# A change to a kernel

A Trainium2 kernel in raw Bass. Each change is traced through the code before it is run; then its result is given, and at the end why.

## The inputs

From the reference program:

~~~python
D_MODEL = 1024
BATCH = 1
SEQ = 256
DEPTH = 2
N_META = 16
LEAD = 128
HG_WIDTH = 512
HG_HEADS = 4
HG_DK = 128
HG_DV = 128
HG_CHUNK = 64
DA_WIDTH = 512
DA_HEADS = 4
DA_DQK = 64
DA_DV = 128
Q_BLOCK = 128
REL_BUCKETS = 32
REL_MAX_DIST = 128
D_FF_DENSE = 2816
N_EXPERTS = 8
TOP_K = 2
D_FF_EXPERT = 3584
MOE_BLOCK = 128
EPS = 1e-6
NEG = -1e30
LB_MAX = 0.999
MIX_WIDTH = HG_WIDTH + DA_WIDTH
W_IN_COLS = 4 * HG_WIDTH + 2 * (DA_HEADS * 2 * DA_DQK) + DA_HEADS * DA_DV
N_DENSE = (DEPTH + 1) // 2
N_MOE = DEPTH // 2
kernel_name = 'hybrid_hgrn2_diffattn_moe'
_drawn_inputs = setup_inputs
def setup_inputs(seed: int = 0) -> dict:
    key = jax.random.key(seed)
    ks = jax.random.split(key, 20)
    f32 = jnp.float32
    nrm = lambda k, shape, scale: jax.random.normal(k, shape, f32) * scale
    gain = lambda k, shape: 1.0 + 0.02 * jax.random.normal(k, shape, f32)
    return {
        'x': nrm(ks[0], (BATCH, SEQ, D_MODEL), 1.0),
        'meta': nrm(ks[1], (N_META, D_MODEL), 1.0),
        'rel_bias': nrm(ks[2], (REL_BUCKETS, DA_HEADS), 0.5),
        'norm_mix': gain(ks[3], (DEPTH, D_MODEL)),
        'w_in': nrm(ks[4], (DEPTH, D_MODEL, W_IN_COLS), D_MODEL ** -0.5),
        'hg_lb_logits': nrm(ks[5], (DEPTH, HG_WIDTH), 0.5),
        'hg_norm_w': gain(ks[6], (DEPTH, HG_DV)),
        'da_lambda': nrm(ks[7], (DEPTH, 4, DA_DQK), 0.1),
        'da_subln_w': gain(ks[8], (DEPTH, DA_DV)),
        'w_out': nrm(ks[9], (DEPTH, MIX_WIDTH, D_MODEL), MIX_WIDTH ** -0.5),
        'norm_ffn': gain(ks[10], (DEPTH, D_MODEL)),
        'dense_w1': nrm(ks[11], (N_DENSE, D_MODEL, D_FF_DENSE), D_MODEL ** -0.5),
        'dense_w3': nrm(ks[12], (N_DENSE, D_MODEL, D_FF_DENSE), D_MODEL ** -0.5),
        'dense_w2': nrm(ks[13], (N_DENSE, D_FF_DENSE, D_MODEL), D_FF_DENSE ** -0.5),
        'moe_router': nrm(ks[14], (N_MOE, D_MODEL, N_EXPERTS), D_MODEL ** -0.5),
        'moe_w1': nrm(ks[15], (N_MOE, N_EXPERTS, D_MODEL, D_FF_EXPERT), D_MODEL ** -0.5),
        'moe_w3': nrm(ks[16], (N_MOE, N_EXPERTS, D_MODEL, D_FF_EXPERT), D_MODEL ** -0.5),
        'moe_w2': nrm(ks[17], (N_MOE, N_EXPERTS, D_FF_EXPERT, D_MODEL), D_FF_EXPERT ** -0.5),
        'final_norm': gain(ks[18], (D_MODEL,)),
    }
def setup_inputs(seed=0):
    import zlib
    import numpy as np
    out = dict(_drawn_inputs(seed))
    spreads = {}
    factors = {'hg_norm_w': 8.956,
     'final_norm': 24.375,
     'da_subln_w': 3.466,
     'hg_lb_logits': 3.027,
     'norm_ffn': 3.079}
    for name, (base, spread) in spreads.items():
        noise = np.random.default_rng([zlib.crc32(name.encode()), seed]).standard_normal(out[name].shape)
        drawn = base * np.exp(spread * noise) if base else spread * noise
        out[name] = jnp.asarray(drawn.astype(out[name].dtype))
    for name, factor in factors.items():
        out[name] = (out[name] * factor).astype(out[name].dtype)
    return out
~~~

## The kernel

This version passes the check below. Parts that the changes do not touch are left out, as marked.

~~~python
from contextlib import ExitStack
import math
import numpy as np
import concourse.bass as bass
from concourse import mybir
P = 128
D = 1024
DC = D // P
META = 16
SEQ = 256
T = META + SEQ
SEG = [(0, META), (META, P), (META + P, P)]
HEADS = 4
HW = 512
# ... lines 15 to 18 left out
FD = 2816
FC = FD // P
FE = 3584
NE = 8
SL = 512
NS = FE // SL
JC = SL // P
RING = 3
SLOT = 4096
HRING = 14
HSLOT = SLOT // 2
UNIT = 1024
NW = 4
AHEAD = NW - 1
OVER = 3
# ... lines 34 to 60 left out
def general_tasks():
    order = [("vec",), ("rel",)] + [("xT", c) for c in range(DC)]
    for l in (0, 1):
        order.append(("ssq", 2 * l))
        order += [("proj", l, s, j) for s in ORDER1 for j in range(JC)]
        order += [("vt", l, "dv", g) for g in range(3)]
        order += [("proj", l, s, j) for s in ORDER2 for j in range(JC)]
# ... lines 68 to 72 left out
        if l == 0:
            order += [("wo", d) for d in range(DC)]
            order.append(("ssq", 1))
            for i in range(0, FC, JC):
                order += [(k, f) for k in ("g", "u") for f in range(i, min(i + JC, FC))]
# ... lines 78 to 85 left out
def prefix_slots():
    slots = []
    for l in (0, 1):
        slots += [("w_in", (l, s)) for s in ORDER1 + ORDER2]
        slots += [("w_out", (l, half)) for half in (0, 1)]
        if l == 0:
            slots += [(w, i) for i in range(-(-FC // JC)) for w in ("w1", "w3")]
            slots += [("w2", (half, i)) for half in (0, 1) for i in range(3)]
# ... lines 94 to 96 left out
def prefix_units():
# ... lines 98 to 102 left out
    for l in (0, 1):
        for s in ORDER1 + ORDER2:
            units += [(SLOT_OF[("w_in", (l, s))], "cols", j, HW, ("proj", l, s, j)) for j in range(JC)]
        if l == 0:
            units += [(SLOT_OF[("w_out", (0, d // 4))], "cols", d % 4, HW, ("wo", d)) for d in range(DC)]
            for i in range(0, FC, JC):
                n = min(JC, FC - i)
                for k, w in (("g", "w1"), ("u", "w3")):
                    units += [(SLOT_OF[(w, i // JC)], "cols", j, n * P, (k, i + j)) for j in range(n)]
            for half in (0, 1):
                for u in range(FC // 2):
                    units.append((SLOT_OF[("w2", (half, u // 4))], "rows", u % 4, HW,
                                  count() if u < FC // 2 - 1 else ("down", half)))
# ... lines 116 to 121 left out
UNITS, UNITS_COUNTED = prefix_units()
UNIT_OF = {u[4]: n for n, u in enumerate(UNITS)}
LAST_UNIT = {u[0]: n for n, u in enumerate(UNITS)}
def expert_slots():
    order = [("w1", 0), ("w3", 0)]
    for s in range(1, NS):
        order += [("w1", s), ("w3", s), ("w2", s - 1)]
    return order + [("w2", NS - 1)]
EXPERT = expert_slots()
EXPERT_AT = {key: n for n, key in enumerate(EXPERT)}
# ... lines 132 to 137 stand in the diff
def build(nc, A, out):
    with ExitStack() as ctx:
        def sb(name, shape, dt=F32):
            return ctx.enter_context(nc.sbuf_tensor(name, shape, dt))
        def sem(name):
            return ctx.enter_context(nc.semaphore(name))
# ... lines 144 to 163 left out
        W_TILES = HRING // 2 * HSLOT
        W_SPLIT = HRING * HSLOT
        W_HT = W_SPLIT + 2 * NW * UNIT
# ... lines 167 to 169 left out
        W_END = W_BIAS + HEADS * T
        ring = at("ring", 0, [P, HRING * HSLOT])
        tiles = at("tiles", W_TILES, [P, 12 * HEADS * T])
        WH = at("w_hi", W_SPLIT, [P, NW, UNIT], F32R)
        WL = at("w_lo", W_SPLIT + NW * UNIT, [P, NW, UNIT], F32R)
# ... lines 175 to 193 left out
        het_hi = at("expert_hT_hi", W_END + 2 * SL, [P, 2, SL], F32R)
        het_lo = at("expert_hT_lo", W_END + 4 * SL, [P, 2, SL], F32R)
        tabs = at("expert_tables", W_END + 6 * SL, [P, 8 * P + DC * NE])
        scratch = nc.dram_tensor("bias_rows", [HEADS, P, RELW], F32, kind="Internal")
# ... lines 198 to 201 left out
        DQ, DK, DV, HV = heads(0), heads(1), heads(2), heads(3)
        EF, SG, Q, G, K, LF, B, ODA = (heads(i) for i in range(4, 12))
# ... lines 204 to 231 left out
        HTOK, UTOK, UTR, NFW, FNW, YS, JUNK, OUTT = h_tok, u_tok, u_tokT, norm_w, norm_w, y_sb, junk, u_tok
        PH, PG, PT = (tabs[:, 2 * i * P:2 * (i + 1) * P].rearrange("p (t s) -> p t s", t=2) for i in range(3))
        IOTA = tabs[:, 6 * P:7 * P]
        UPPER = tabs[:, 7 * P:8 * P]
        ROUT = tabs[:, 8 * P:8 * P + DC * NE].rearrange("p (c e) -> p c e", c=DC)
# ... lines 237 to 255 left out
        TMPG = cols(208, 8)
        banks = [ctx.enter_context(nc.psum_tensor(f"bank{i}", [P, 512], F32)) for i in range(8)]
        g_full = [sem(f"general_full{i}") for i in range(NGB)]
        g_drained = [sem(f"general_drained{i}") for i in range(NGB)]
        def gbank(task):
            return banks[TURN[task] % NGB]
        def full(eng, task):
            i = TURN[task]
            eng.wait_ge(g_full[i % NGB], i // NGB + 1)
        def drained(eng, task):
            i = TURN[task]
            eng.wait_ge(g_drained[i % NGB], i // NGB + 1)
# ... lines 268 to 270 left out
        half_full = [sem(f"half_slot_full{i}") for i in range(HRING)]
        hi_ready = sem("weights_hi_ready")
        lo_ready = sem("weights_lo_ready")
        unit_done = sem("unit_done")
# ... lines 275 to 283 left out
        def half_slot(g):
            return ring[:, (g % HRING) * HSLOT:(g % HRING + 1) * HSLOT]
        def unit_used(eng, n):
            end = UNITS[n][4]
            if end[0] == "count":
                eng.wait_ge(unit_done, end[1])
            elif end[0] == "down":
                eng.wait_ge(down_full, 4 * end[1] + 4)
            else:
                full(eng, end)
        def unit_source(n):
            slot_n, kind, i, width, _ = UNITS[n]
            if kind == "cols":
# ... lines 297 to 299 left out
        def split(buffer, n, chunks):
            return buffer[:, n % NW, :].rearrange("p (c n) -> p c n", c=chunks)
        def expert_unit_used(eng, n, m):
            kind, s = EXPERT[m // 4]
            if m % 4 < 3:
                eng.wait_ge(unit_done, UNITS_COUNTED + n * COUNTED + 3 * (m // 4) + m % 4 + 1)
            elif kind == "w1":
                eng.wait_ge(G_full[s % 2], n * G_USES[s % 2] + s // 2 + 2)
            elif kind == "w3":
                eng.wait_ge(U_full[s % 2], n * U_USES[s % 2] + s // 2 + 1)
            else:
                eng.wait_ge(down_done, n * NS + s + 1)
        def split_hi(act, n):
            if n >= len(UNITS):
                return
            src, chunks = unit_source(n)
            act.wait_ge(slot_full[UNITS[n][0] % RING], 16 * (UNITS[n][0] // RING + 1))
            if n >= NW:
                unit_used(act, n - NW)
            act.copy(split(WH, n, chunks), src).then_inc(hi_ready, 1)
        def split_lo(dve, n):
            if n >= len(UNITS):
                return
            src, chunks = unit_source(n)
            dve.wait_ge(hi_ready, n + 1)
            dve.tensor_tensor(split(WL, n, chunks), src, split(WH, n, chunks).bitcast(F32),
                              ALU.subtract).then_inc(lo_ready, 1)
# ... lines 327 to 382 left out
        U_full = [sem(f"up_full{i}") for i in (0, 1)]
        scatter_added = [sem(f"scatter_added{i}") for i in (0, 1)]
        col_ready = sem("routing_column_ready")
        het_hi_ready = sem("expert_hT_hi_ready")
        he_ready = sem("expert_h_ready")
# ... lines 388 to 394 stand in the diff
        mix_float = sem("mix_float_ready")
        out_ready = sem("out_ready")
        out_written = sem("out_written")
        dve_step = sem("dve_step")
        act_step = sem("act_step")
        pool_step = sem("pool_step")
        def chain(eng, signal):
            count = [0]
            def link(ins):
                count[0] += 1
                ins.then_inc(signal, 1)
                eng.wait_ge(signal, count[0])
# ... lines 407 to 421 left out
        def _(sp):
            sp.dma_start(XTOK, A["x"][0].rearrange("(t p) d -> p t d", p=P)).then_inc(x_in, 16)
            sp.dma_start(MTOK, A["meta"]).then_inc(x_in, 16)
            for n, (kind, i) in enumerate(PREFIX):
                if n >= RING:
                    sp.wait_ge(lo_ready, LAST_UNIT[n - RING] + 1)
                if kind == "w_in":
                    c0 = PROJ[i[1]] * HW
                    src = w_in[i[0]][:, :, c0:c0 + HW]
                elif kind == "w_out":
                    src = w_out[i[0]][:, :, i[1] * HW:(i[1] + 1) * HW]
                elif kind == "w2":
                    src = d2[:, 8 * i[1]:min(8 * i[1] + 8, FC), i[0] * HW:(i[0] + 1) * HW]
                else:
                    src = (d1 if kind == "w1" else d3)[:, :, i * SL:min((i + 1) * SL, FD)]
                dst = slot(n)[:, 0:src.shape[1] * src.shape[2]].rearrange("p (c n) -> p c n", c=src.shape[1])
                sp.dma_start(dst, src).then_inc(slot_full[n % RING], 16)
            def half_load(m, expert):
                kind, s = EXPERT[m // 2]
                if kind == "w2":
                    c = s * JC + (m % 2) * 2
                    sp.dma_start(half_slot(m).rearrange("p (c n) -> p c n", c=2),
                                 e2[expert, :, c:c + 2, :]).then_inc(half_full[m % HRING], 16)
                else:
                    c = (m % 2) * 4
# ... lines 447 to 456 stand in the diff
                elif m == HRING // 2:
                    sp.wait_ge(mix_ready, 16)
# ... lines 459 to 472 stand in the diff
        @block.tensor
        def _(pe):
            def bank_free(task):
                i = TURN[task]
                if i >= NGB:
# ... lines 478 to 502 left out
            def split_products(out, w_first, pairs, start, stop):
                for k, (wh, wl, xh, xl) in enumerate(pairs):
                    for p, (w, x) in enumerate(((wh, xh), (wh, xl), (wl, xh))):
                        i = pe.matmul(out, *((w, x) if w_first else (x, w)), start=start and k == 0 and p == 0,
                                      stop=stop and k == len(pairs) - 1 and p == 2)
                return i
            def product(task):
                n = UNIT_OF[task]
                wh, wl = split(WH, n, DC), split(WL, n, DC)
                bank_free(task)
                pe.wait_ge(lo_ready, n + 1)
                fin(split_products(gbank(task)[:, 0:T], True,
                                   [(wh[:, c, :], wl[:, c, :], XH[:, c, :], XL[:, c, :]) for c in range(DC)],
# ... lines 516 to 518 left out
            def to_tokens(l, name, src, k):
                for g, (t0, tn) in enumerate(SEG):
                    task = ("vt", l, name, g)
                    bank_free(task)
                    for h in range(HEADS):
                        i = pe.transpose(gbank(task)[0:tn, h * P:(h + 1) * P], src[:, h, t0:t0 + tn], ident[:, :])
# ... lines 525 to 528 left out
            for l in (0, 1):
                sum_squares(2 * l)
                pe.wait_ge(u_ready, DC * (2 * l + 1))
                for s in ORDER1:
                    for j in range(JC):
                        project(l, s, j)
                drained(pe, ("proj", l, "dv", JC - 1))
# ... lines 536 to 582 left out
                drained(pe, ("proj", l, "hv", JC - 1))
# ... lines 584 to 638 left out
                for n, c in enumerate((4, 5, 6, 7, 0, 1, 2, 3)):
                    task = ("ms", l, c)
                    pe.wait_ge(mix_sq, 2 * l + (1 if c >= 4 else 2))
                    src = LF if c >= 4 else DQ
# ... lines 643 to 647 left out
                if l == 0:
# ... lines 649 to 658 left out
                    for half in (0, 1):
                        for u in range(FC // 2):
                            n = UNIT_OF[("down", 1)] - (2 - half) * (FC // 2) + 1 + u
                            wh, wl = split(WH, n, 2), split(WL, n, 2)
                            pe.wait_ge(lo_ready, n + 1)
# ... lines 664 to 672 left out
                            if u < FC // 2 - 1:
                                i.then_inc(unit_done, 1)
# ... lines 675 to 684 left out
            for half in (0, 1):
                for t in (0, 1):
                    bank_free(("wo1", half, t))
                for u in range(DC // 2):
                    n = UNIT_OF[("wo1", 1, 1)] - (2 - half) * (DC // 2) + 1 + u
                    wh, wl = split(WH, n, 2), split(WL, n, 2)
                    pe.wait_ge(lo_ready, n + 1)
                    last = u == DC // 2 - 1
                    for t in (0, 1):
                        task = ("wo1", half, t)
                        r = slice(META + t * P, META + (t + 1) * P)
                        i = split_products(gbank(task)[:, :], False,
                                           [(wh[:, k, :], wl[:, k, :], XH[:, 2 * u + k, r], XL[:, 2 * u + k, r])
# ... lines 698 to 700 left out
                    if not last:
                        i.then_inc(unit_done, 1)
# ... lines 703 to 712 left out
            for t in (0, 1):
# ... lines 714 to 717 left out
                for c in range(DC):
                    i = pe.matmul(gbank(task)[:, 0:NE], UTR[:, c, t * P:(t + 1) * P], ROUT[:, c, :],
# ... lines 720 to 724 left out
            fin(pe.matmul(gbank(task)[:, 0:NE], UPPER, MASK[:, 0, :], start=True, stop=True), task)
            for task, first in ((("rank", 1), UPPER), (("cnt",), ones[:, :])):
                bank_free(task)
                pe.matmul(gbank(task)[:, 0:NE], ones[:, :], MASK[:, 0, :], start=True, stop=False)
                fin(pe.matmul(gbank(task)[:, 0:NE], first, MASK[:, 1, :], start=False, stop=True), task)
# ... lines 730 to 732 left out
            def gather(n, wait_banks):
                pe.wait_ge(p_ready, n + 1)
                for b in (0, 1):
                    if wait_banks:
                        pe.wait_ge(G_free[b], n * G_USES[b])
                    for c in range(4):
                        o = banks[b][:, c * P:(c + 1) * P]
# ... lines 740 to 743 left out
            def expert_block(n):
                def unit_in(key, u):
                    m = 4 * EXPERT_AT[key] + u
                    pe.wait_ge(lo_ready, len(UNITS) + n * BLOCK_UNITS + m + 1)
                    return (split(b, len(UNITS) + m, 1 if key[0] == "w2" else 2) for b in (WH, WL))
                def up(kind, s):
                    b = s % 2
                    bank0, fulls = (0, G_full) if kind == "w1" else (2, U_full)
                    if kind == "w1":
                        pe.wait_ge(G_free[b], n * G_USES[b] + s // 2 + 1)
                    elif s >= 2:
                        pe.wait_ge(he_ready, n * NS + s - 1)
                    else:
                        pe.wait_ge(scatter_added[b], 2 * n + 1)
                    for u in range(4):
                        wh, wl = unit_in((kind, s), u)
                        i = split_products(banks[bank0 + b][:, :], False,
                                           [(wh[:, k, :], wl[:, k, :], xg_hi[:, 2 * u + k, :], xg_lo[:, 2 * u + k, :])
                                            for k in (0, 1)], u == 0, u == 3)
                        i.then_inc(unit_done if u < 3 else fulls[b], 1)
                def turn_h(s):
                    pe.wait_ge(he_ready, n * NS + s + 1)
                    if s > 0:
                        pe.wait_ge(heT_ready, n * NS + s)
# ... lines 768 to 784 stand in the diff
                    if s == 0:
                        pe.wait_ge(pg_ready, n + 1)
                        for t in (0, 1):
                            i = pe.transpose(banks[7][:, t * P:(t + 1) * P], PG[:, t, :], ident[:, :])
                        i.then_inc(pT_full, 1)
                    else:
                        turn_h(s - 1)
# ... lines 792 to 808 stand in the diff
            pe.wait_ge(regs_ready, 1)
            over = pe.value_load(regs[0:1, 0:1], min_val=0, max_val=OVER)
            for j in range(OVER):
                with pe.If(over > j):
                    expert_block(NE + j)
# ... lines 814 to 819 stand in the diff
            act.dma_start(VEC[40:42, :], A["hg_norm_w"]).then_inc(vec_in, 16)
            act.dma_start(VEC[42:44, :], A["da_subln_w"]).then_inc(vec_in, 16)
            act.dma_start(REL[0:32, :], A["rel_bias"]).then_inc(vec_in, 16)
            act.dma_start(ONEHOT, A["buckets"]).then_inc(vec_in, 16)
            act.dma_start(ident[:, :], A["ident"]).then_inc(consts_in, 16)
            act.dma_start(MASKF, A["masks"]).then_inc(consts_in, 16)
            act.dma_start(LAMIN, A["da_lambda"].rearrange("l a d -> (l a d)").partition_broadcast(P)).then_inc(lam_in, 16)
            full(act, ("rel",))
            drain(act.copy(RELROW, gbank(("rel",))[0:HEADS, 0:RELW]), ("rel",))
# ... lines 829 to 851 left out
            def halves(k):
                for c in range(DC):
                    act.wait_ge(uf_ready, DC * k + c + 1)
                    act.copy(XH[:, c, :], UF[:, c, :]).then_inc(xh_ready, 1)
            def copy_proj(l, s, dst):
                for j in range(JC):
                    task = ("proj", l, s, j)
                    split_hi(act, UNIT_OF[task] + AHEAD)
                    full(act, task)
                    drain(act.copy(dst[:, j, :], gbank(task)[:, 0:T]), task)
            def copy_vt(l, name, k):
                for g, (t0, tn) in enumerate(SEG):
                    task = ("vt", l, name, g)
                    full(act, task)
                    drain(act.copy(vtok[0:tn, k, g, :], gbank(task)[0:tn, :]), task)
            units0 = 0
            av0 = 0
            for n in range(AHEAD):
                split_hi(act, n)
            for l in (0, 1):
# ... lines 872 to 913 left out
                for i in range(16):
# ... lines 915 to 918 left out
                    if s != "hf":
                        task = ("proj", l, s, j)
                        full(act, task)
                        drain(act.copy(dsts[s][:, j, :], gbank(task)[:, 0:T]), task)
# ... lines 923 to 926 left out
                    if i == 5:
                        drained(act, ("proj", l, "hf", JC - 1))
# ... lines 929 to 946 left out
                for g in (0, 1):
# ... lines 948 to 950 left out
                    drain(act.copy(KTOK[0:tn, g, :], gbank(task)[0:tn, :]), task)
# ... lines 952 to 958 left out
                for g in segs_out(l):
# ... lines 960 to 962 left out
                    drain(act.copy(OHG[:, :, t0:t0 + tn],
# ... lines 964 to 980 left out
                for h in (4, 5, 6, 7, 0, 1, 2, 3):
                    act.wait_ge(mix_float, 8 * l + (h + 4) % 8 + 1)
                    act.copy(XH[:, h, o0:T], (ODA if h >= 4 else OHG)[:, h % 4, o0:T]).then_inc(mh_ready, 1)
                if l == 0:
                    for c in range(DC):
                        split_hi(act, UNIT_OF[("wo", c)] + AHEAD)
# ... lines 987 to 990 left out
                    def act_high(f):
                        drained(act, ("u", f))
                        act.copy(act_hi[:, f, :], ACTF[:, f % 2, :]).then_inc(ah_ready, 1)
                    for i in range(0, FC, JC):
                        n = min(JC, FC - i)
                        for f in range(i, i + n):
                            split_hi(act, UNIT_OF[("g", f)] + AHEAD)
                            task = ("g", f)
                            full(act, task)
                            drain(act.activation(SGF[:, f % JC, :], gbank(task)[:, 0:T], ACT.Silu), task)
# ... lines 1001 to 1006 stand in the diff
                        act.wait_ge(down_drained, c + 1)
                        act.activation(SQ[:, c, :], hT[:, c, :], ACT.Square).then_inc(sq_ready, 1)
            act.wait_ge(mix_ready, 16)
            for t in (0, 1):
                for g in (0, 1):
                    task = ("hTt", t, g)
                    full(act, task)
                    drain(act.copy(HTOK[:, t, g * 512:(g + 1) * 512], gbank(task)[:, :]), task)
            for u in range(DC):
                split_hi(act, UNIT_OF[("wo1", 1, 1)] - DC + 1 + u + AHEAD)
# ... lines 1017 to 1023 left out
            for t in (0, 1):
                for g in (0, 1):
                    task = ("rT", t, g)
                    full(act, task)
                    drain(act.copy(UTR[:, 4 * g:4 * g + 4, t * P:(t + 1) * P],
                                   gbank(task)[:, :].rearrange("p (c t) -> p c t", c=4)), task)
            act.wait_ge(top_ready, 2)
            act.activation(GATE2[:, :, 1], GATE2[:, :, 1], ACT.Exp).then_inc(gate_exp, 1)
            def gather_high(b, n):
                act.wait_ge(G_full[b], n)
                act.copy(xg_hi[:, 4 * b:4 * b + 4, :], banks[b][:, :].rearrange("p (c s) -> p c s", c=4)
# ... lines 1035 to 1059 stand in the diff
                        high(m + AHEAD)
                        if kind == "w3" and u == 0 and s > 0:
                            turn(s - 1)
                        m += 1
                    if kind == "w1":
                        b = s % 2
                        act.wait_ge(G_full[b], n * G_USES[b] + s // 2 + 2)
                        if s >= 2:
                            act.wait_ge(he_ready, n * NS + s - 1)
                        act.activation(SGE[:, b, :], banks[b][:, :], ACT.Silu).then_inc(G_free[b], 1)
                        if s == 0:
# ... lines 1071 to 1081 stand in the diff
            over = act.value_load(regs[0:1, 0:1], min_val=0, max_val=OVER)
# ... lines 1083 to 1088 stand in the diff
            link(act.activation(RSUM[:, 2:4], RSUM[:, 2:4], ACT.Ln, scale=1.0 / D, bias=eps_t[:, 0:1]))
            act.activation(RSUM[:, 2:4], RSUM[:, 2:4], ACT.Exp, scale=-0.5).then_inc(tok_rstd, 1)
        @block.vector
        def _(dve):
            link = chain(dve, dve_step)
            dve.memset(ones[:, :], 1.0)
# ... lines 1095 to 1104 left out
            dve.tensor_reduce(lamt[:, 0:4], LAMP.rearrange("p (k d) -> p k d", d=64), AX.X, ALU.add).then_inc(lam_ready, 1)
# ... lines 1106 to 1109 left out
            link(dve.tensor_tensor(lbt[:, 1, :], vecT[:, 32:36], vecT[:, 36:40], ALU.subtract))
            dve.tensor_scalar(lbt[:, 1, :], lbt[:, 1, :], -FLOOR, None, ALU.min).then_inc(lam_ready, 1)
            for l in (0, 1):
                e = lamt[:, 4 + 2 * l:6 + 2 * l]
                link(dve.tensor_tensor(lamt[:, 8 + l:9 + l], e[:, 1:2], e[:, 0:1], ALU.subtract))
                link(dve.tensor_scalar(lamt[:, 8 + l:9 + l], lamt[:, 8 + l:9 + l], -lam_init(l), None, ALU.add))
                link(dve.tensor_scalar(subw[:, l:l + 1], vecT[:, 42 + l:43 + l], 1.0 - lam_init(l), None, ALU.mult))
            dve.wait_ge(lam_ready, 4)
            link(dve.tensor_scalar(lbt[:, 1, :], lbt[:, 1, :], 1.0, None, ALU.add))
            link(dve.reciprocal(lbt[:, 1, :], lbt[:, 1, :]))
            link(dve.tensor_scalar(lbt[:, 1, :], lbt[:, 1, :], 0.0, LB_MAX, ALU.max, ALU.min))
            dve.tensor_scalar(omlb[:, 1, :], lbt[:, 1, :], -1.0, 1.0, ALU.mult, ALU.add).then_inc(init_done, 1)
# ... lines 1122 to 1125 left out
            def normed(k, col):
# ... lines 1127 to 1130 left out
                for c in range(DC):
                    dve.wait_ge(xh_ready, DC * k + c + 1)
                    dve.tensor_tensor(XL[:, c, :], UF[:, c, :], XH[:, c, :].bitcast(F32),
                                      ALU.subtract).then_inc(u_ready, 1)
            def softmax_in(l, i):
# ... lines 1136 to 1146 left out
                for c in (0, 1):
                    ins = dve.scalar_tensor_tensor(S2[b][0:qn, c, 0:kn], banks[3 + c][0:qn, 0:kn], 0.125,
                                                   bias[0:qn, h, b0:b0 + kn], ALU.mult, ALU.add)
# ... lines 1150 to 1153 left out
            def softmax_out(l, i):
# ... lines 1155 to 1166 left out
                dve.scalar_tensor_tensor(AA[b][0:qn, 0:kn], S2[b][0:qn, 0, 0:kn], r[:, 0:1], AA[b][0:qn, 0:kn],
                                         ALU.mult, ALU.add).then_inc(a_ready, 1)
            units0 = 0
            lv0 = 0
            for l in (0, 1):
# ... lines 1172 to 1251 left out
                for h in (4, 5, 6, 7, 0, 1, 2, 3):
                    dve.wait_ge(mh_ready, 8 * l + (h + 4) % 8 + 1)
                    dve.tensor_tensor(XL[:, h, o0:T], (ODA if h >= 4 else OHG)[:, h % 4, o0:T],
                                      XH[:, h, o0:T].bitcast(F32), ALU.subtract).then_inc(mix_ready, 1)
                units0 += len(units)
                lv0 += len(levels)
                if l == 0:
                    for d in range(DC):
# ... lines 1260 to 1262 left out
                        drain(dve.tensor_tensor(hT[:, d, :], hT[:, d, :], gbank(task)[:, 0:T], ALU.add), task)
                    drained(dve, ("wo", DC - 1))
                    normed(1, 16)
                    def act_low(f):
                        dve.wait_ge(ah_ready, f + 1)
                        dve.tensor_tensor(act_lo[:, f, :], ACTF[:, f % 2, :], act_hi[:, f, :].bitcast(F32),
                                          ALU.subtract).then_inc(al_ready, 1)
                    for i in range(0, FC, JC):
# ... lines 1271 to 1273 left out
                        for f in range(i, i + n):
# ... lines 1275 to 1280 left out
                            drain(dve.tensor_tensor(ACTF[:, f % 2, :], SGF[:, f % JC, :], gbank(task)[:, 0:T],
                                                    ALU.mult), task)
                            act_low(f)
                    for half in (0, 1):
                        for u in range(FC // 2):
                            split_lo(dve, UNIT_OF[("u", FC - 1)] + 1 + half * (FC // 2) + u + AHEAD)
                        for d in range(4):
                            dve.wait_ge(down_full, 4 * half + d + 1)
                            h = hT[:, 4 * half + d, :]
                            dve.tensor_tensor(h, h, banks[(3 + 4 * half + d) % 8][:, 0:T], ALU.add
                                              ).then_inc(down_drained, 1)
                    dve.wait_ge(down_drained, 8)
            for half in (0, 1):
                for u in range(DC // 2):
                    split_lo(dve, UNIT_OF[("wo1", 1, 1)] - (2 - half) * (DC // 2) + 1 + u + AHEAD)
                for t in (0, 1):
# ... lines 1297 to 1300 left out
                    drain(dve.tensor_tensor(h, h, gbank(task)[:, :], ALU.add), task)
# ... lines 1302 to 1307 left out
            for t in (0, 1):
                task = ("logit", t)
                full(dve, task)
                drain(dve.tensor_copy(LG[:, t, :], gbank(task)[:, 0:NE]), task)
# ... lines 1312 to 1315 left out
                for k in (0, 1):
                    link(dve.tensor_scalar(OH[:, t, k, :], IOTA[:, 0:NE], IDXF[:, t, k:k + 1], None, ALU.is_equal))
                dve.tensor_tensor(MASK[:, t, :], OH[:, t, 0, :], OH[:, t, 1, :], ALU.add).then_inc(mask_ready, 1)
                dve.tensor_tensor(GATE2[:, t, 1:2], MX[:, t, 1:2], MX[:, t, 0:1], ALU.subtract).then_inc(top_ready, 1)
            dve.wait_ge(mask_ready, 2)
            dve.wait_ge(gate_exp, 1)
            link(dve.tensor_scalar(GATE2[:, :, 0], GATE2[:, :, 1], 1.0, None, ALU.add))
# ... lines 1323 to 1325 left out
            for t in (0, 1):
                link(dve.tensor_scalar(TMP8[:, t, :], OH[:, t, 0, :], GATE2[:, t, 0:1], None, ALU.mult))
                link(dve.scalar_tensor_tensor(GX[:, t, 0:NE], OH[:, t, 1, :], GATE2[:, t, 1:2], TMP8[:, t, :],
                                              ALU.mult, ALU.add))
                task = ("rank", t)
                full(dve, task)
                link(dve.tensor_scalar(TMP8[:, t, :], gbank(task)[:, 0:NE], 1.0, None, ALU.add))
                drain(dve.tensor_tensor(TMP8[:, t, :], TMP8[:, t, :], MASK[:, t, :], ALU.mult), task)
                drained(dve, task)
                link(dve.tensor_scalar(RM[:, t, 0:NE], TMP8[:, t, :], -1.0, None, ALU.add))
            full(dve, ("cnt",))
            drain(dve.tensor_scalar(OV, gbank(("cnt",))[:, 0:NE], float(P), None, ALU.is_gt), ("cnt",))
            drained(dve, ("cnt",))
            link(dve.tensor_tensor_scan(CUM, ONE8, OV, 0.0, ALU.mult, ALU.add))
            link(dve.tensor_copy(EID[:, 0:1], CUM[:, 7:8]))
            for j in range(OVER):
                link(dve.tensor_scalar(SEL, CUM, float(j + 1), None, ALU.is_equal))
                link(dve.tensor_tensor(SEL, SEL, OV, ALU.mult))
                link(dve.tensor_tensor(TMPG, SEL, IOTA[:, 0:NE], ALU.mult))
                link(dve.tensor_reduce(EID[:, 1 + j:2 + j], TMPG, AX.X, ALU.add))
                for t in (0, 1):
                    link(dve.tensor_scalar(TMP8[:, t, :], RM[:, t, 0:NE], -float(P), None, ALU.add))
                    link(dve.tensor_tensor(TMP8[:, t, :], TMP8[:, t, :], SEL, ALU.mult))
                    link(dve.tensor_reduce(RM[:, t, NE + j:NE + j + 1], TMP8[:, t, :], AX.X, ALU.add))
# ... lines 1350 to 1355 stand in the diff
                                  xg_hi[:, 4 * b:4 * b + 4, :].bitcast(F32), ALU.subtract).then_inc(G_free[b], 1)
            def onehot(n, step):
                dve.tensor_copy(TMPG[:, 0:2], RM[:, :, n]).then_inc(col_ready, 1)
                dve.wait_ge(col_ready, step)
                for t in (0, 1):
                    ins = dve.tensor_scalar(PH[:, t, :], IOTA, TMPG[:, t:t + 1], None, ALU.is_equal)
                ins.then_inc(p_ready, 1)
            dve.wait_ge(regs_ready, 1)
            onehot(0, 1)
            for b in (0, 1):
                gather_low(b, 0)
            for b in (0, 1):
                dve.memset(TMPG[:, 6 + b:7 + b], 0.0).then_inc(scatter_added[b], 1)
            def expert_block(n):
                dve.wait_ge(p_ready, n + 1)
                dve.tensor_copy(TMPG[:, 4:6], GX[:, :, n]).then_inc(col_ready, 1)
                dve.wait_ge(col_ready, 2 * n + 2)
                for t in (0, 1):
                    ins = dve.tensor_scalar(PG[:, t, :], PH[:, t, :], TMPG[:, 4 + t:5 + t], None, ALU.mult)
                ins.then_inc(pg_ready, 1)
                dve.wait_ge(pg_ready, n + 1)
# ... lines 1377 to 1388 stand in the diff
                                      ALU.subtract).then_inc(heT_ready, 1)
                def product(s):
                    b = s % 2
                    dve.wait_ge(U_full[b], n * U_USES[b] + s // 2 + 1)
                    dve.wait_ge(G_free[b], n * G_USES[b] + s // 2 + 2)
# ... lines 1394 to 1401 stand in the diff
                        low(m + AHEAD)
                        if kind == "w3" and u == 0 and s > 0:
                            turn(s - 1)
                        m += 1
# ... lines 1406 to 1422 stand in the diff
            for j in range(OVER):
                with dve.If(over > j):
                    expert_block(NE + j)
            dve.wait_ge(fnw_in, 16)
            dve.memset(stat[:, 0:1], 0.0).then_inc(tok_sum, 1)
# ... lines 1428 to 1432 left out
        def _(pool):
            link = chain(pool, pool_step)
            pool.wait_ge(init_done, 2)
            for l in (0, 1):
                pool.wait_ge(f_sig, l + 1)
                for h in range(HEADS):
                    ins = pool.tensor_scalar(LF[:, h, :], SG[:, h, :], omlb[:, l, h:h + 1], lbt[:, l, h:h + 1],
                                             ALU.mult, ALU.add)
                ins.then_inc(f_gate, 1)
                full(pool, ("vt", l, "dv", 2))
                drained(pool, ("proj", l, "hq", JC - 1))
# ... lines 1444 to 1448 left out
                for t0, tn in SEG[0:2]:
                    end = B[:, :, t0 + tn - 1:t0 + tn].to_broadcast([P, HEADS, tn])
                    ins = pool.tensor_tensor(KEND[:, :, t0:t0 + tn], end, B[:, :, t0:t0 + tn], ALU.subtract)
                ins.then_inc(kdiff, 1)
                drained(pool, ("proj", l, "hg", JC - 1))
# ... lines 1454 to 1462 left out
                full(pool, ("proj", l, "hv", JC - 1))
# ... lines 1464 to 1466 left out
                def difference(v):
# ... lines 1468 to 1470 left out
                    for half in (0, 1):
                        src = level_part(B, m, half)
                        ref = level_part(B, m, 0)
                        ref = ref[:, :, m - 1:m] if m <= 8 else ref[:, :, :, m - 1:m]
                        ins = pool.tensor_tensor(level_part(DD[v % 2], m, half), src,
                                                 ref.to_broadcast(list(src.shape)), ALU.subtract)
# ... lines 1477 to 1545 left out
~~~

## The check

Each version is built for the chip and then run in the instruction-level simulator with its race detector on. The run must end, and the outputs must be finite and agree with the reference within bounds. A version can fail by a data race, a semaphore race, a deadlock, NaN or inf, wrong values, a read of memory that it has not written, or a refusal by the build. The simulator fills memory that was never written with NaN and refuses most reads of bytes that still belong to an earlier tile.

## Change 1, to the kernel above

~~~diff
--- before.py
+++ after.py
@@ -132,6 +132,7 @@
 BLOCK_HALVES = 2 * len(EXPERT)
 BLOCK_UNITS = 4 * len(EXPERT)
 assert BLOCK_HALVES % HRING == 0 and BLOCK_UNITS % NW == 0
+EARLY = AHEAD // 2 + 1
 COUNTED = 3 * len(EXPERT)
 G_USES = [5, 4]
 U_USES = [6, 5]
@@ -388,7 +389,8 @@
         heT_full = sem("expert_hT_full")
         heT_ready = sem("expert_hT_ready")
         down_done = sem("expert_down_done")
-        y_ready = sem("expert_y_ready")
+        y_half_full = sem("expert_y_half_full")
+        y_ready = [sem(f"expert_y_ready{i}") for i in (0, 1)]
         pT_full = sem("scatter_onehot_full")
         pT_ready = sem("scatter_onehot_ready")
         xg_hi_ready = sem("gathered_hi_ready")
@@ -447,10 +449,14 @@
                     sp.dma_start(half_slot(m).rearrange("p (c n) -> p c n", c=4),
                                  (e1 if kind == "w1" else e3)[expert, :, c:c + 4, s * SL:(s + 1) * SL]
                                  ).then_inc(half_full[m % HRING], 16)
-            def block_load(expert, blk):
-                for m in range(BLOCK_HALVES):
-                    sp.wait_ge(lo_ready, len(UNITS) + blk * BLOCK_UNITS + 2 * (m - HRING) + 2)
-                    half_load(m, expert)
+            def load_when_split(m, expert, blk):
+                sp.wait_ge(lo_ready, len(UNITS) + blk * BLOCK_UNITS + 2 * (m - HRING) + 2)
+                half_load(m, expert)
+            def block_load(expert, blk, after):
+                for m in range(EARLY, BLOCK_HALVES):
+                    load_when_split(m, expert, blk)
+                for m in range(EARLY):
+                    load_when_split(m, after, blk + 1)
             for m in range(BLOCK_HALVES):
                 if m < 2 * RING:
                     sp.wait_ge(lo_ready, LAST_UNIT[len(PREFIX) - RING + m // 2] + 1)
@@ -459,14 +465,17 @@
                 elif m >= HRING:
                     sp.wait_ge(lo_ready, len(UNITS) + 2 * (m - HRING) + 2)
                 half_load(m, 0)
-            with sp.Fori(1, NE) as e:
-                block_load(e, e)
+            for m in range(EARLY):
+                load_when_split(m, 1, 1)
+            with sp.Fori(1, NE - 1) as e:
+                block_load(e, e, e + 1)
             sp.wait_ge(regs_ready, 1)
             over = sp.value_load(regs[0:1, 0:1], min_val=0, max_val=OVER)
             eids = [sp.value_load(regs[0:1, 1 + j:2 + j], min_val=0, max_val=NE - 1) for j in range(OVER)]
+            block_load(NE - 1, NE - 1, eids[0])
             for j in range(OVER):
                 with sp.If(over > j):
-                    block_load(eids[j], NE + j)
+                    block_load(eids[j], NE + j, eids[min(j + 1, OVER - 1)])
             sp.wait_ge(out_ready, 1)
             sp.dma_start(out[0].rearrange("(t p) d -> p t d", p=P), OUTT[:, :, :]).then_inc(out_written, 16)
             sp.wait_ge(out_written, 16)
@@ -768,17 +777,26 @@
                     for j in range(JC):
                         i = pe.transpose(banks[4][:, j * P:(j + 1) * P], HE[:, s % 2, j * P:(j + 1) * P], ident[:, :])
                     i.then_inc(heT_full, 1)
+                def down_part(s, j, half):
+                    wh, wl = unit_in(("w2", s), j)
+                    c = slice(j * P, (j + 1) * P)
+                    d = slice(half * 512, (half + 1) * 512)
+                    return split_products(banks[5 + half][:, :], False,
+                                          [(wh[:, 0, d], wl[:, 0, d], het_hi[:, s % 2, c], het_lo[:, s % 2, c])],
+                                          s == 0 and j == 0, s == NS - 1 and j == JC - 1)
                 def down(s):
                     pe.wait_ge(heT_ready, n * NS + s + 1)
                     for j in range(JC):
-                        wh, wl = unit_in(("w2", s), j)
-                        c = slice(j * P, (j + 1) * P)
-                        for half in (0, 1):
-                            d = slice(half * 512, (half + 1) * 512)
-                            i = split_products(banks[5 + half][:, :], False,
-                                               [(wh[:, 0, d], wl[:, 0, d], het_hi[:, s % 2, c], het_lo[:, s % 2, c])],
-                                               s == 0 and j == 0, s == NS - 1 and j == JC - 1)
-                        i.then_inc(unit_done if j < JC - 1 else down_done, 1)
+                        down_part(s, j, 0)
+                        down_part(s, j, 1).then_inc(unit_done if j < JC - 1 else down_done, 1)
+                def down_last():
+                    s = NS - 1
+                    pe.wait_ge(heT_ready, n * NS + s + 1)
+                    for j in range(JC):
+                        i = down_part(s, j, 0)
+                    i.then_inc(y_half_full, 1)
+                    for j in range(JC):
+                        down_part(s, j, 1).then_inc(unit_done if j < JC - 1 else down_done, 1)
                 pe.wait_ge(G_free[1], n * G_USES[1] + 1)
                 for s in range(NS):
                     up("w1", s)
@@ -792,17 +810,17 @@
                     up("w3", s)
                     if s > 0:
                         down(s - 1)
+                turn_h(NS - 1)
                 gather(n + 1, True)
-                turn_h(NS - 1)
-                down(NS - 1)
+                down_last()
                 pe.wait_ge(pT_ready, n + 1)
-                pe.wait_ge(y_ready, 2 * n + 2)
-                for t in (0, 1):
-                    for half in (0, 1):
-                        if t == 1:
-                            pe.wait_ge(scatter_added[half], 2 * n + 2)
-                        pe.matmul(banks[2 + half][:, :], PT[:, t, :], YS[:, half * 512:(half + 1) * 512],
-                                  start=True, stop=True).then_inc(U_full[half], 1)
+                for half in (0, 1):
+                    pe.wait_ge(y_ready[half], n + 1)
+                    for t in (0, 1):
+                        if half == 1:
+                            pe.wait_ge(scatter_added[t], 2 * n + 2)
+                        pe.matmul(banks[2 + t][:, :], PT[:, t, :], YS[:, half * 512:(half + 1) * 512],
+                                  start=True, stop=True).then_inc(U_full[t], 1)
             gather(0, False)
             with pe.Fori(0, NE) as e:
                 expert_block(e)
@@ -814,6 +832,7 @@
         @block.scalar
         def _(act):
             link = chain(act, act_step)
+            act.preload_act_table_set("natural_log_exp_and_others")
             act.dma_start(VEC[0:16, :], A["norm_mix"].rearrange("l (c p) -> (l c) p", p=P)).then_inc(vec_in, 16)
             act.dma_start(VEC[16:32, :], A["norm_ffn"].rearrange("l (c p) -> (l c) p", p=P)).then_inc(vec_in, 16)
             act.dma_start(VEC[32:40, :], A["hg_lb_logits"].rearrange("l (c p) -> (l c) p", p=P)).then_inc(vec_in, 16)
@@ -1001,6 +1020,7 @@
                         for f in range(i, i + n):
                             split_hi(act, UNIT_OF[("u", f)] + AHEAD)
                             act_high(f)
+                    act.preload_act_table_set("natural_log_exp_and_others")
                     for u in range(FC):
                         split_hi(act, UNIT_OF[("u", FC - 1)] + 1 + u + AHEAD)
                     for c in range(DC):
@@ -1035,25 +1055,30 @@
                          ).then_inc(xg_hi_ready, 1)
             for b in (0, 1):
                 gather_high(b, 1)
+            def high_unit(n, m):
+                half = m // 2
+                if m % 2 == 0:
+                    act.wait_ge(half_full[half % HRING],
+                                n * (16 * BLOCK_HALVES // HRING) + 16 * (half // HRING + 1))
+                if m >= NW:
+                    expert_unit_used(act, n, m - NW)
+                elif type(n) is not int or n > 0:
+                    expert_unit_used(act, n - 1, BLOCK_UNITS + m - NW)
+                else:
+                    unit_used(act, len(UNITS) + m - NW)
+                src = half_slot(half)[:, (m % 2) * UNIT:(m % 2 + 1) * UNIT]
+                act.copy(WH[:, (len(UNITS) + m) % NW, :], src).then_inc(hi_ready, 1)
             def expert_block(n):
                 def high(m):
-                    if m >= BLOCK_UNITS:
-                        return
-                    half = m // 2
-                    if m % 2 == 0:
-                        act.wait_ge(half_full[half % HRING],
-                                    n * (16 * BLOCK_HALVES // HRING) + 16 * (half // HRING + 1))
-                    if m >= NW:
-                        expert_unit_used(act, n, m - NW)
-                    src = half_slot(half)[:, (m % 2) * UNIT:(m % 2 + 1) * UNIT]
-                    act.copy(WH[:, (len(UNITS) + m) % NW, :], src).then_inc(hi_ready, 1)
+                    if m < BLOCK_UNITS:
+                        high_unit(n, m)
+                    else:
+                        high_unit(n + 1, m - BLOCK_UNITS)
                 def turn(s):
                     act.wait_ge(heT_full, n * NS + s + 1)
                     if s >= 2:
                         act.wait_ge(down_done, n * NS + s - 1)
                     act.copy(het_hi[:, s % 2, :], banks[4][:, :]).then_inc(het_hi_ready, 1)
-                for m in range(AHEAD):
-                    high(m)
                 m = 0
                 for kind, s in EXPERT:
                     for u in range(4):
@@ -1071,11 +1096,14 @@
                             act.wait_ge(pT_full, n + 1)
                             act.copy(PT, banks[7][:, 0:2 * P].rearrange("p (t s) -> p t s", t=2)).then_inc(pT_ready, 1)
                     if (kind, s) == ("w2", NS - 2):
+                        turn(NS - 1)
                         for b in (0, 1):
                             gather_high(b, n * G_USES[b] + G_USES[b] + 1)
-                        turn(NS - 1)
-                act.wait_ge(down_done, n * NS + NS)
-                act.copy(YS[:, 0:512], banks[5][:, :]).then_inc(y_ready, 1)
+                        act.wait_ge(y_half_full, n + 1)
+                        act.copy(YS[:, 0:512], banks[5][:, :]).then_inc(y_ready[0], 1)
+            for m in range(AHEAD):
+                high_unit(0, m)
+            act.preload_act_table(ACT.Silu)
             with act.Fori(0, NE) as e:
                 expert_block(e)
             act.wait_ge(regs_ready, 1)
@@ -1083,6 +1111,7 @@
             for j in range(OVER):
                 with act.If(over > j):
                     expert_block(NE + j)
+            act.preload_act_table_set("natural_log_exp_and_others")
             act.wait_ge(tok_sum, 3)
             for t in (0, 1):
                 link(act.activation(JUNK[:, :], HTOK[:, t, :], ACT.Square, accum_out=RSUM[:, 2 + t:3 + t]))
@@ -1350,6 +1379,11 @@
                     link(dve.tensor_tensor(TMP8[:, t, :], GX[:, t, 0:NE], SEL, ALU.mult))
                     link(dve.tensor_reduce(GX[:, t, NE + j:NE + j + 1], TMP8[:, t, :], AX.X, ALU.add))
             dve.tensor_copy(regs[:, 0:4], EID).then_inc(regs_ready, 1)
+            def low_unit(n, m):
+                dve.wait_ge(hi_ready, len(UNITS) + n * BLOCK_UNITS + m + 1)
+                i = (len(UNITS) + m) % NW
+                src = half_slot(m // 2)[:, (m % 2) * UNIT:(m % 2 + 1) * UNIT]
+                dve.tensor_tensor(WL[:, i, :], src, WH[:, i, :].bitcast(F32), ALU.subtract).then_inc(lo_ready, 1)
             def gather_low(b, n):
                 dve.wait_ge(xg_hi_ready, 2 * n + b + 1)
                 dve.tensor_tensor(xg_lo[:, 4 * b:4 * b + 4, :], banks[b][:, :].rearrange("p (c s) -> p c s", c=4),
@@ -1377,12 +1411,7 @@
                 dve.wait_ge(G_full[1], n * G_USES[1] + 1)
                 onehot(n + 1, 2 * n + 3)
                 def low(m):
-                    if m >= BLOCK_UNITS:
-                        return
-                    dve.wait_ge(hi_ready, len(UNITS) + n * BLOCK_UNITS + m + 1)
-                    i = (len(UNITS) + m) % NW
-                    src = half_slot(m // 2)[:, (m % 2) * UNIT:(m % 2 + 1) * UNIT]
-                    dve.tensor_tensor(WL[:, i, :], src, WH[:, i, :].bitcast(F32), ALU.subtract).then_inc(lo_ready, 1)
+                    low_unit(n, m)
                 def turn(s):
                     dve.wait_ge(het_hi_ready, n * NS + s + 1)
                     dve.tensor_tensor(het_lo[:, s % 2, :], banks[4][:, :], het_hi[:, s % 2, :].bitcast(F32),
@@ -1394,8 +1423,6 @@
                     if s >= 2:
                         dve.wait_ge(heT_full, n * NS + s - 1)
                     dve.tensor_tensor(HE[:, b, :], SGE[:, b, :], banks[2 + b][:, :], ALU.mult).then_inc(he_ready, 1)
-                for m in range(AHEAD):
-                    low(m)
                 m = 0
                 for kind, s in EXPERT:
                     for u in range(4):
@@ -1406,17 +1433,19 @@
                     if kind == "w3":
                         product(s)
                     if (kind, s) == ("w2", NS - 2):
+                        turn(NS - 1)
                         for b in (0, 1):
                             gather_low(b, n + 1)
-                        turn(NS - 1)
                 dve.wait_ge(down_done, n * NS + NS)
-                dve.tensor_copy(YS[:, 512:1024], banks[6][:, :]).then_inc(y_ready, 1)
-                for t in (0, 1):
-                    for half in (0, 1):
-                        dve.wait_ge(U_full[half], n * U_USES[half] + (5 if half == 0 else 4) + t)
+                dve.tensor_copy(YS[:, 512:1024], banks[6][:, :]).then_inc(y_ready[1], 1)
+                for half in (0, 1):
+                    for t in (0, 1):
+                        dve.wait_ge(U_full[t], n * U_USES[t] + (5 if t == 0 else 4) + half)
                         h = HTOK[:, t, half * 512:(half + 1) * 512]
-                        dve.tensor_tensor(h, h, banks[2 + half][:, :], ALU.add
-                                          ).then_inc(scatter_added[half], 1)
+                        dve.tensor_tensor(h, h, banks[2 + t][:, :], ALU.add
+                                          ).then_inc(scatter_added[t], 1)
+            for m in range(AHEAD):
+                low_unit(0, m)
             with dve.Fori(0, NE) as e:
                 expert_block(e)
             over = dve.value_load(regs[0:1, 0:1], min_val=0, max_val=OVER)
~~~

### Trace

1. The diff, hunk by hunk.
 - `EARLY = AHEAD // 2 + 1`: a new constant, 2.
 - `y_ready` becomes two semaphores, and `y_half_full` is new.
 - SP: `block_load` starts at half `EARLY` and then loads two halves of the following block. Block 7 is taken out of the loop and placed after `regs_ready`. Touches `ring`, `half_full`.
 - PE: `down_part` and `down_last` (banks 5, 6). `turn_h(NS - 1)` moves before `gather`. The scatter loops swap, so banks 2 and 3 are now chosen by `t`.
 - ACT: four table preloads.
 - ACT: `high_unit` crosses block borders. `turn(NS - 1)` moves before `gather_high`. The copy of bank 5 to `YS` moves and waits on `y_half_full`.
 - DVE: `low_unit` crosses borders. `turn` moves, the `YS` copy signals `y_ready[1]`, and the adds swap loops.

2. Constants. `NS` = 3584/512 = 7 and `JC` = 4. `EXPERT` holds 2 + 6*3 + 1 = 21 entries, so `BLOCK_HALVES` = 42 and `BLOCK_UNITS` = 84. `NW` = 4 and `AHEAD` = 3. The last four entries come from `order += [("w1", s), ("w3", s), ("w2", s - 1)]` at s = 6 and from `[("w2", NS - 1)]`. They are entry 17 w1/6 (units 68..71), entry 18 w3/6 (72..75), entry 19 w2/5 (76..79) and entry 20 w2/6 (80..83).

3. SP loads. Can an early load overwrite a half still in use? For block 1, m = 0, `load_when_split` waits for `lo_ready` >= len(UNITS) + 84 - 26 = len(UNITS) + 58. The slot previously held half 28 of block 0, which is units 56 and 57, so both are split by then. m = 1 waits for 60 and covers units 58, 59. Block 1 then continues with halves 2..41. Every half is loaded once, in slot order. The last trips pass `eids[min(j + 1, OVER - 1)]`, which the value load bounds to 0..7. This closes.

4. SP and `regs_ready`. Could SP wait on a signal that comes too late? `dve.tensor_copy(regs[:, 0:4], EID).then_inc(regs_ready, 1)` stands before DVE's first expert block, and SP needs it only at block 7. It closes.

5. Half arrival. `high_unit(n + 1, 0)` waits for `half_full[0]` at (n+1)*48 + 16. Each slot gets 42/14 = 3 loads of 16 per block, and the early load is the first of block n+1. Units 0, 1, 2 touch halves 0 and 1, which are exactly the `EARLY` two. The count agrees.

6. Buffer reuse in `WH`. `high_unit(n + 1, 0)` overwrites the buffer of unit 80 and calls `expert_unit_used(act, n, 80)`, a wait on `unit_done` for the first of the last three counted units. In `down_last` those increments come from half 1, j = 0..2, after all of half 0. PE matmuls complete in program order, as the Trainium skill's TensorE page states, so the release covers both readings. For e = 0, m = 3, the wait is (e-1)*7 + 7 = 0 on `down_done`. It gives no protection itself, but the earlier `G_full` wait in `gather_high` puts ACT behind PE's later work, after its `wo1` matmuls. This holds.

7. Scatter. U_full[0] receives w3 uses at s = 0, 2, 4, 6 and then two scatters, 6 in all. U_full[1] receives 3 + 2 = 5. DVE waits for 5 + half and 4 + half, which match. The second product into bank 2 + t waits for `scatter_added[t]` >= 2n + 2. The memset gave 1 and the first add of block 0 gives 2. The order holds within each bank.

8. The moved `turn`. PE's `turn_h(6)` now precedes `gather`. ACT runs `turn(6)` after entry 19, on `heT_full` >= 7n + 7, which PE gives without needing the gather. ACT then runs `gather_high`, waiting on the gather that PE issues next. DVE follows in the same order: `turn(6)`, then `gather_low`. No crossing arises here.

9. The moved `YS` copy in ACT. The lines `act.wait_ge(y_half_full, n + 1)` and `act.copy(YS[:, 0:512], banks[5][:, :])` stand at the indent of `turn(NS - 1)`, inside `if (kind, s) == ("w2", NS - 2)`. That test is met at entry 19, not entry 20. Which units has ACT split when it reaches the wait? Each trip issues `high(m + AHEAD)`:
 - first trip of a block, m = 0: unit 3;
 - a middle trip, m = 40: unit 43;
 - entry 19, m = 76..79: units 79, 80, 81, 82.
 Unit 83 is issued at m = 80, the first trip of entry 20, which lies after the wait.

10. What does PE need before `y_half_full`? `down_last` runs `for j in range(JC): i = down_part(s, j, 0)` and only then `i.then_inc(y_half_full, 1)`. `down_part(6, 3, 0)` calls `unit_in(("w2", 6), 3)`, where m = 4*20 + 3 = 83 and the wait is `lo_ready` >= len(UNITS) + n*84 + 84. For n = 0 that is len(UNITS) + 84.

11. Can another instruction supply that count? `lo_ready` is raised by `low_unit`, and unit 83 waits `hi_ready` >= len(UNITS) + 84. The expert increments of `hi_ready` come from `act.copy(WH...)` in `high_unit`, one per unit in order. Units 0..2 are issued before the loop, 3..82 by the trips m = 0..79, making len(UNITS) + 83. DVE at m = 80 therefore waits for a copy that ACT has not reached. ACT's wait is on its own instruction stream, so a later copy cannot pass it.

12. The cycle is:
 - ACT waits for `y_half_full` = 1;
 - PE's fourth half-0 product waits for the low part of unit 83;
 - DVE's low part waits for the high part of unit 83;
 - that high part is behind ACT's wait.
 Is the buffer for unit 83 perhaps already filled? It is (len(UNITS) + 83) % 4, which still holds unit 79, so its contents cannot stand in, and the wait is numeric anyway. The three earlier units pass: unit 82 needs unit 78, used in `down(5)`, which PE has run. The stall comes exactly at j = 3, in block 0, on every schedule.

13. Remaining places. Bank 5 is read by ACT while PE would write bank 6, so there is no bank conflict. `YS` half 0 is overwritten only after `y_half_full`, which follows the previous scatter in PE order. The preloads add table loads before activations; the arguments the builder accepts cannot be read from these lines. The Trainium skill's ScalarE page does put Exp and Ln together in the named set `natural_log_exp_and_others`.

14. Weighing. The prefetch across blocks, the SP order and the scatter swap all count correctly. The `YS` copy sits one entry too early by one unit: it needs all four units of w2/6 split, while only three have been. The forecast is a deadlock at the end of the first expert block, ahead of any possible later fault. The residual doubt is a build refusal of the preload calls.

Verdict before the run: it deadlocks (chance of passing: 3 in 100).

### Result

The version deadlocked.

~~~text
DeadlockException: Deadlock detected!
simulate(): machine quiescent with 38 timeline(s) still parked — deadlock:
  core 0 I-10266: parked on SemWait { wait: SyncWait { sync_type: semaphore, id: 201, ant_name: Some("expert_y_half_full"), wait_mode: sem_ge_reg, wait_value: None, wait_reg: Some("Activation_tmp_9867") }, receive_overhead_ns: 8 }
  core 0 I-12937: parked on SemWait { wait: SyncWait { sync_type: semaphore, id: 123, ant_name: Some("weights_hi_ready"), wait_mode: sem_ge_reg, wait_value: None, wait_reg: Some("DVE_tmp_12934") }, receive_overhead_ns: 7 }
  core 0 I-13858: parked on SemWait { wait: SyncWait { sync_type: semaphore, id: 96, ant_name: Some("barrier_Pool_Activation_PE_DVE_SP_gather"), wait_mode: sem_ge_imm, wait_value: Some(4), wait_reg: None }, receive_overhead_ns: 8 }
  core 0 I-312: parked on SemWait { wait: SyncWait { sync_type: semaphore, id: 124, ant_name: Some("weights_lo_ready"), wait_mode: sem_ge_reg, wait_value: None, wait_reg: Some("SP_tmp_309") }, receive_overhead_ns: 0 }
  core 0 I-6504: parked on SemWait { wait: SyncWait { sync_type: semaphore, id: 124, ant_name: Some("weights_lo_ready"), wait_mode: sem_ge_reg, wait_value: None, wait_reg: Some("PE_tmp_6501") }, receive_overhead_ns: 29 }
[cut]
~~~

## Trying a fix

Steps 9 to 12 found it: `expert_y_half_full` is ACT's parked wait at entry 19, `weights_hi_ready` is DVE's wait for unit 83, and PE's parked `weights_lo_ready` wait fits its low part. The copy must follow the split of unit 83, at the first trip of entry 20.

~~~diff
--- before.py
+++ after.py
@@ -1084,4 +1084,7 @@
                     for u in range(4):
                         high(m + AHEAD)
+                        if (kind, s) == ("w2", NS - 1) and u == 0:
+                            act.wait_ge(y_half_full, n + 1)
+                            act.copy(YS[:, 0:512], banks[5][:, :]).then_inc(y_ready[0], 1)
                         if kind == "w3" and u == 0 and s > 0:
                             turn(s - 1)
@@ -1100,6 +1103,4 @@
                         for b in (0, 1):
                             gather_high(b, n * G_USES[b] + G_USES[b] + 1)
-                        act.wait_ge(y_half_full, n + 1)
-                        act.copy(YS[:, 0:512], banks[5][:, :]).then_inc(y_ready[0], 1)
             for m in range(AHEAD):
                 high_unit(0, m)
~~~

At m = 80 ACT first issues unit 83, whose buffer is released by `down(5)`, and only then waits. PE can finish all four half-0 products without the next block's units, which ACT splits afterwards. Each block still gives one `y_half_full` and one `y_ready[0]`. Bank 5 stays untouched until PE has waited for `y_ready[0]`. The risk is a fault in the later blocks or the final stage, which the deadlock hid; the recounted semaphores make that small. Chance of passing: 88 in 100.

The patched version passed the check.

The run confirms that the cycle is gone and that no later fault stops the whole version; no run tested a single hunk alone, and it was not run on a chip. The patch cures the fault and keeps the split of half 0 from half 1, giving up only the earlier place of the copy. "at the first trip of entry 20" is one choice: the end of the unit loop also follows unit 83.

## Why change 1 failed

The deciding rule comes from the code: an engine's wait must not stand ahead of an instruction of the same engine that the awaited signal needs. Before change 1 the `YS` copy stood after the unit loop, behind `down_done`, when the block's units had all been issued. A chip would hang too (not run): the Trainium skill's page on debugging hangs lists unsatisfiable semaphore waits as a cause.

The trace in hindsight. Steps 9 to 12 decided it, and they hold.

Step 6 leans partly on left-out lines: the end of `gather`, where `G_full` must be raised, is not printed. Step 13 left the preload arguments open; the first result settles that the build accepted them, since the simulator ran. That run stopped in the cycle, so it did not test the scatter swap of step 7. The patched version passed with the swap in it.

To carry over. When a wait is moved earlier inside a software-pipelined loop, list which prefetches that engine has already issued at that point, and check that the awaited signal needs none of those still behind the wait.
